# A change to a kernel

A Trainium2 kernel in raw Bass. Each change is traced through the code before it is run; then its result is given, and at the end why.

## The inputs

From the reference program:

~~~python
D_MODEL = 1024
BATCH = 1
SEQ = 1024
DEPTH = 1
DEC_BATCH = 8
DEC_SEQ = 4
PAST_LEN = 8192
PAGE_SIZE = 128
D_MIX = 2 * D_MODEL
D_SSM = D_MIX // 2
SSM_HEAD_DIM = 64
SSM_HEADS = D_SSM // SSM_HEAD_DIM
SSM_GROUPS = 2
HEADS_PER_GROUP = SSM_HEADS // SSM_GROUPS
SSM_STATE = 128
CONV_K = 4
C_CONV = D_SSM + 2 * SSM_GROUPS * SSM_STATE
SSD_CHUNK = 128
D_SG = D_MIX - D_SSM
SG_CHUNK = 128
SG_HEADS = 8
SG_HEAD_DIM = D_SG // SG_HEADS
IN_COLS = D_SSM + C_CONV + SSM_HEADS + 2 * D_SG
N_EXPERT_GROUPS = 4
EXPERTS_PER_GROUP = 8
N_EXPERTS = N_EXPERT_GROUPS * EXPERTS_PER_GROUP
TOP_K = 2
D_FF_EXPERT = D_MODEL // 2
MOE_BLOCK = 128
EPS = 1e-6
kernel_name = 'hymba_ssd_gmlp_hiermoe_step'
~~~

The reference program's inputs, by name, type and shape:

~~~text
x_prompt: float32 [1, 1024, 1024]
x_sample: float32 [8, 4, 1024]
state_conv: float32 [1, 8, 3, 1536]
state_ssm: float32 [1, 8, 2, 8, 64, 128]
norm_mix_w: float32 [1, 1024]
w_in: float32 [1, 1024, 4624]
conv_w: float32 [1, 4, 1536]
conv_b: float32 [1, 1536]
dt_bias: float32 [1, 16]
a_log: float32 [1, 16]
d_skip: float32 [1, 16]
ssm_norm_w: float32 [1, 1024]
sg_norm_w: float32 [1, 1024]
sg_w: float32 [1, 8, 128, 128]
sg_b: float32 [1, 8, 128]
w_out: float32 [1, 2048, 1024]
norm_ffn_w: float32 [1, 1024]
w_router_group: float32 [1, 1024, 4]
b_router_group: float32 [1, 4]
w_router_expert: float32 [1, 1024, 32]
b_router_expert: float32 [1, 32]
w_gate: float32 [1, 32, 1024, 512]
w_up: float32 [1, 32, 1024, 512]
w_down: float32 [1, 32, 512, 1024]
norm_final_w: float32 [1024]
~~~

## The kernel

This version passes the check below. Parts that the changes do not touch are left out, as marked.

~~~python
import math
from contextlib import ExitStack
import concourse.bass as bass
from concourse import mybir
ALU = mybir.AluOpType
ACT = mybir.ActivationFunctionType
AX = mybir.AxisListType
F32 = mybir.dt.float32
I32 = mybir.dt.int32
U32 = mybir.dt.uint32
F32R = mybir.dt.float32r
P = 128
D = 1024
KT = D // P
SEQ = 1024
DEC_B, DEC_S = 8, 4
TS = DEC_B * DEC_S
T = SEQ + TS
NT = SEQ // P
HEADS, HD, NSTATE, GROUPS = 16, 64, 128, 2
# ... lines 21 to 23 left out
E, EG, EPG = 32, 4, 8
FF = D // 2
EPS = 1e-6
MAXBLK = -(-2 * T // P) + E
MINBLK = E
WIDE = MAXBLK + MAXBLK % 2
# ... lines 30 to 35 left out
def wait(eng, sem, value):
    if not (isinstance(value, int) and value <= 0):
        eng.wait_ge(sem, value)
def then_own(eng, ins, sem, value):
    ins.then_inc(sem, 1)
    eng.wait_ge(sem, value)
def rows_of(t):
    return TS if isinstance(t, int) and t == NT else P
def split_product(nc, acc, parts_l, parts_r, start, stop):
    (lh, ll), (rh, rl) = parts_l, parts_r
    nc.tensor.matmul(acc, lh, rh, start=start, stop=False)
    nc.tensor.matmul(acc, lh, rl, start=False, stop=False)
    return nc.tensor.matmul(acc, ll, rh, start=False, stop=stop)
# ... lines 49 to 53 left out
    def after(ins):
        done(ins)
        pool.wait_ge(C["const_made"], made[0])
    def select(t, pattern, base, mult, op=ALU.is_ge, fill=0.0):
        after(nc.gpsimd.affine_select(out=t, in_=t, compare_op=op, fill=fill, base=base, pattern=pattern,
                                      channel_multiplier=mult))
# ... lines 60 to 63 left out
    for name, step, mult, op in (("le", 1, -1, ALU.is_ge), ("lt", 1, -1, ALU.is_gt), ("gt", -1, 1, ALU.is_gt)):
# ... lines 65 to 88 left out
SMALL_AT = 152320
ARENA = 203904
# ... lines 91 to 93 left out
def front(nc, A, S, C, bank):
    with ExitStack() as ctx:
        def sem(name):
            return ctx.enter_context(nc.semaphore(name))
        at = S["at"]
        used = [SMALL_AT]
        def own(name, shape, dt=F32):
            t = at(name, used[0], shape, dt)
            used[0] += -(-4 * math.prod(shape[1:]) // 32) * 32
            assert used[0] <= ARENA, (name, used[0])
            return t
# ... lines 105 to 158 left out
        def late(name, shape):
# ... lines 160 to 182 left out
        hn = [at("hn0", SMALL_AT, [P, D]), at("hn1", SMALL_AT + 7168, [P, D])]
        junk = at("junk", SMALL_AT + 11264, [P, D])
# ... lines 185 to 198 left out
        zeroed, consts_done = sem("zeroed"), sem("consts_done")
        out_stored = sem("front_out_stored")
# ... lines 201 to 240 left out
        def rows(t):
            return slice(t * P, t * P + rows_of(t))
        block = ctx.enter_context(nc.Block())
        @block.sync
        def _(sp):
            def load_w(q):
                sp.dma_start(w[q % 2][:], A["w_in_tiles"][q]).then_inc(w_loaded[q % 2], 16)
            def load_x(t):
                src = xs if t == NT else xp[rows(t), :]
# ... lines 250 to 314 left out
            for i in range(NT):
# ... lines 316 to 357 left out
                sp.dma_start(A["ssm_sample"][i], old[:]).then_inc(old_stored, 16)
# ... lines 359 to 369 left out
            sp.dma_start(A["ssm_prompt"], state[:]).then_inc(out_stored, 16)
            sp.dma_start(z_s[:], S["z"][SEQ:T, :]).then_inc(z_loaded, 16)
            def store_h(t):
                sp.wait_ge(h_ready, 2 * t + 2)
                sp.dma_start(S["h"][rows(t), :], hx[t % GROUP][0:rows_of(t), :]).then_inc(h_stored, 16)
            def store_hn(t):
                sp.wait_ge(normed, NT + 1 + t + 1)
                sp.dma_start(S["hn"][rows(t), :], hn[t % 2][0:rows_of(t), :]).then_inc(hn_stored[t % 2], 16)
# ... lines 378 to 383 left out
            for g in range(3):
                for k in range(16):
# ... lines 386 to 398 left out
                    elif k == 13:
                        sp.wait_ge(yT_stored, 16 * (NT + 1))
                        sp.dma_start(ffn_w[:], A["norm_ffn_w"][0].partition_broadcast(P)).then_inc(ffn_loaded, 16)
# ... lines 402 to 419 left out
                    if g == 2 and k == 5:
                        sp.wait_ge(vn_ready, NT + 1)
                        sp.dma_start(A["sg_v_sample"], v[NT % 2][0:TS, :]).then_inc(out_stored, 16)
# ... lines 423 to 425 left out
            for p in range(4):
                sp.dma_start(S["wgu"][:, 2 * p:2 * p + 2].rearrange("p k n f -> p (k n f)"), A["w_gate_up"][0, p]).then_inc(S["gate_up_loaded"][p], 16)
# ... lines 428 to 430 left out
            for p in range(4):
                sp.dma_start(S["wd"][:, p, :], A["w_down"][0, p * P:(p + 1) * P, :]).then_inc(S["down_loaded"][p], 16)
            sp.wait_ge(tail_stored, 16)
            sp.wait_ge(out_stored, 32)
# ... lines 435 to 439 left out
        def _(pe):
# ... lines 441 to 473 left out
            def turn(q):
# ... lines 475 to 479 left out
                for g in range(3):
# ... lines 481 to 486 left out
                    for s in range(4 if g < 2 else 1):
                        t = 4 * g + s
                        r = rows_of(t)
                        dst = bank[3 + g][:, s * P:(s + 1) * P] if t < NT else bank[5][0:TS, 384:512]
                        last = nc.tensor.transpose(dst, feat[j][:, t * P:t * P + r], C["ident"][:])
# ... lines 492 to 506 left out
                last = nc.tensor.transpose(bank[6][0:r, 32 * t:32 * t + 32], dt_raw[:, rows(t)], C["ident"][0:32, 0:32])
# ... lines 508 to 514 left out
            for q in range(3, Q_V):
# ... lines 516 to 529 left out
                if q == Q_Z + 3:
                    pe.wait_ge(seg_ready, 1)
                    acc = bank[6][0:TS, :].rearrange("p (h l) -> p h l", h=HEADS)
                    nc.tensor.matmul(acc, gt_s_r[:], seg_hs[:], start=True, stop=False)
                    nc.tensor.matmul(acc, gt_s_r[:], seg_ls[:], start=False, stop=True).then_inc(seg_psum, 1)
# ... lines 535 to 551 left out
            def turn_y(t, y_t):
                r = rows_of(t)
                pe.wait_ge(yn_ready, t + 1)
                banks = bank[3:5] if t < NT - 1 else bank[6:8]
# ... lines 556 to 564 left out
                        last = nc.tensor.transpose(banks[half][:, q * P:q * P + r], y_t[0:r, k * P:(k + 1) * P], C["ident"][0:r, 0:r])
                    last.then_inc(yT_psum, 1)
            for i in range(NT):
# ... lines 568 to 577 left out
                def sums(quarters):
                    for q in quarters:
                        if q >= 2:
                            pe.wait_ge(seg_exp, 4 * i + q)
                        acc = bank[6 + q % 2][:].rearrange("p (h l) -> p h l", h=4)
                        nc.tensor.matmul(acc, gt_r[:], seg_h[:, 4 * q:4 * q + 4, :], start=True, stop=False)
                        nc.tensor.matmul(acc, gt_r[:], seg_l[:, 4 * q:4 * q + 4, :], start=False, stop=True).then_inc(seg_psum, 1)
                def diag(hd):
# ... lines 586 to 614 left out
                if i == 0:
                    pe.wait_ge(yd_used, 2)
                    pe.wait_ge(decay_ready, 2)
                    pe.wait_ge(zeroed, 4)
# ... lines 619 to 668 left out
                        last = nc.tensor.transpose(banks[half][:, q * P:q * P + r], hn[t % 2][0:r, k * P:(k + 1) * P], C["ident"][0:r, 0:r])
# ... lines 670 to 676 left out
            def counts(g):
                pe.wait_ge(assigned, g + 1)
                acc = bank[7][:, 0:E * (GROUP + 1)].rearrange("p (t e) -> p t e", e=E)
# ... lines 680 to 743 left out
                                last = nc.tensor.transpose(bank[6 + c // 4][0:TS, (c % 4) * P:(c % 4 + 1) * P], yoT_s[:, c, :], C["ident"][:])
# ... lines 745 to 773 left out
        def _(act):
            links = [0]
            S["act_own"] = act_own, links
            def after(ins):
                links[0] += 1
                then_own(act, ins, act_own, links[0])
            def norm_stats(t):
# ... lines 781 to 784 left out
                nc.scalar.activation(stat[j][0:r, 1:2], stat[j][0:r, 0:1], ACT.Sqrt, bias=C["eps"][0:r, :],
                                     scale=1.0 / D).then_inc(rms_done, 1)
# ... lines 787 to 829 left out
            for q in range(Q_Z):
# ... lines 831 to 843 left out
                nc.scalar.activation(feat[j][:], conv[j][:], ACT.Silu, bias=cb[:, q:q + 1]).then_inc(feat_ready, 1)
                if q == 2:
                    act.wait_ge(dt_ready, 1)
                    after(nc.scalar.activation(dt_work[:, 3, :], dt_work[:, 1, :], ACT.Exp))
                    nc.scalar.activation(dt_work[:, 4, :], dt_work[:, 3, :], ACT.Ln, bias=1.0).then_inc(dt_act, 1)
# ... lines 849 to 874 left out
            def y_stats(t, y_t, dump):
# ... lines 876 to 881 left out
                nc.scalar.activation(st_y[0:r, 2:4], st_y[0:r, 0:2], ACT.Sqrt, bias=C["eps"][0:r, :], scale=2.0 / D).then_inc(y_rms, 1)
# ... lines 883 to 931 left out
            def v_stats(t):
# ... lines 933 to 940 left out
                nc.scalar.activation(st_v[t % 2][0:r, 1:2], st_v[t % 2][0:r, 0:1], ACT.Sqrt, bias=C["eps"][0:r, :], scale=1.0 / D).then_inc(v_rms, 1)
# ... lines 942 to 946 left out
            def h_stats(t):
# ... lines 948 to 951 left out
                nc.scalar.activation(st_h[0:r, 1:2], st_h[0:r, 0:1], ACT.Sqrt, bias=C["eps"][0:r, :], scale=1.0 / D).then_inc(rms_done, 1)
            def evict_hnT(t, banks):
                r = rows_of(t)
                wait(act, logits_psum, t - GROUP + 1)
                for half in range(2):
                    act.wait_ge(rowsT_psum, 2 * (NT + 1) + 2 * t + half + 1)
                    nc.scalar.copy(hnT[t % GROUP][:, 4 * half:4 * half + 4, 0:r],
                                   banks[half][:].rearrange("p (k t) -> p k t", k=4)[:, :, 0:r]).then_inc(rowsT_copied, 1)
# ... lines 960 to 975 left out
            for g in range(3):
                for k in range(16):
# ... lines 978 to 980 left out
                    if g == 0:
# ... lines 982 to 986 left out
                        if k == 8:
                            act.wait_ge(out_stored, 16)
# ... lines 989 to 1003 left out
            def high_first(pieces):
                for p in pieces:
                    act.wait_ge(S["gate_up_loaded"][p], 16)
                    ks = slice(2 * p, 2 * p + 2)
                    nc.scalar.copy(S["wgu_h"][:, ks], S["wgu"][:, ks]).then_inc(S["gu_high"], 1)
# ... lines 1009 to 1018 left out
        def _(dve):
            for j in range(2):
                nc.vector.memset(raw[j][:, 0:3], 0.0).then_inc(zeroed, 1)
# ... lines 1022 to 1026 left out
            def after(ins):
                linked(ins)
                dve.wait_ge(dve_own, links[0])
# ... lines 1030 to 1055 left out
            nc.vector.memset(state[:], 0.0).then_inc(zeroed, 1)
            nc.vector.memset(r8[:], -1.0).then_inc(zeroed, 1)
# ... lines 1058 to 1135 left out
            dve.wait_ge(zeroed, 4)
# ... lines 1137 to 1175 left out
            def evict_yT(t):
                r = rows_of(t)
                banks = bank[3:5] if t < NT - 1 else bank[6:8]
                wait(dve, yT_stored, 16 * t)
                for half in range(2):
                    ks = slice(4 * half, 4 * half + 4)
                    dve.wait_ge(yT_psum, 2 * t + half + 1)
# ... lines 1183 to 1196 left out
            for i in range(NT):
# ... lines 1198 to 1232 left out
                for g in range(GROUPS):
# ... lines 1234 to 1237 left out
                    ins = nc.vector.tensor_tensor(y[:, s], y[:, s], z[:, s], ALU.mult)
# ... lines 1239 to 1265 left out
            def finish_sg(t):
# ... lines 1267 to 1270 left out
                for q in range(2):
# ... lines 1272 to 1274 left out
                    if r == P:
                        ins = nc.vector.tensor_tensor(ysgt[:, hs, :], got, sgb[:, hs, :], ALU.add)
                    else:
                        for hh in range(4):
                            seqs = lambda s: s.rearrange("p (b s) -> p b s", s=DEC_S)
                            ins = nc.vector.tensor_tensor(seqs(ysgt[:, 4 * q + hh, 0:TS]), seqs(got[:, hh, :]),
# ... lines 1281 to 1298 left out
            def add_x(t):
# ... lines 1300 to 1302 left out
                for half in range(2):
# ... lines 1304 to 1306 left out
                    nc.vector.tensor_tensor(hx[a][0:r, s], bank[2 * a + half][0:r, :], hx[a][0:r, s], ALU.add).then_inc(h_ready, 1)
# ... lines 1308 to 1318 left out
            def settle():
                links[0] += 1
                dve.sem_inc(dve_own, 1)
            def read_logits(t, acc):
                r = rows_of(t)
                dve.wait_ge(logits_psum, t + 1)
                nc.vector.tensor_tensor(lg[0:r, t % GROUP, 0:EG + E], acc[0:r, 0:EG + E], b_router[0:r, :], ALU.add).then_inc(lg_read, 1)
# ... lines 1326 to 1377 left out
                after(nc.vector.tensor_tensor(S["gate"][:, tiles, :], top, wide(r1[:, 3, :], 2), ALU.mult))
# ... lines 1379 to 1383 left out
                after(nc.vector.tensor_tensor(S["before"][:, tiles, :], got[:, 0:GROUP, :], run[:].unsqueeze(1).to_broadcast([P, GROUP, E]), ALU.add))
                nc.vector.tensor_tensor(run[:], got[:, GROUP, :], run[:], ALU.add).then_inc(counted, 1)
            def place(g):
# ... lines 1387 to 1399 left out
                    linked(nc.vector.tensor_scalar(S["place"][:, 2 * t + k, :], C["column_no"][:], rank[:, a // 2, k:k + 1], C["token_no"][:, t, k:k + 1],
                                                   ALU.is_equal, ALU.mult))
# ... lines 1402 to 1464 left out
        def _(pool):
# ... lines 1466 to 1468 left out
            def store_turned(q, dst, col):
                j = 0 if q >= Q_V else q % 2
                pool.wait_ge(tr_free, 3 * turn_of(q) + 3)
                pool.dma_start(dst[0:SEQ, col:col + P].rearrange("(t p) c -> p t c", p=P), stage[j][:, 0:NT, :]).then_inc(stage_stored[j], 16)
                pool.dma_start(dst[SEQ:T, col:col + P], stage[j][0:TS, NT, :]).then_inc(stage_stored[j], 16)
            def segs(i):
                pool.wait_ge(seg_psum, 4 * i + 1)
                for seg, part in ((seg_h, dta_h), (seg_l, dta_l)):
                    ins = nc.gpsimd.tensor_tensor(seg[:], C["le"][:].unsqueeze(1).to_broadcast([P, HEADS, P]),
# ... lines 1478 to 1484 left out
            for q in range(Q_V - 1):
# ... lines 1486 to 1493 left out
                if q == Q_Z + 1:
                    pool.wait_ge(consts_done, N_CONSTS)
                    for seg, part in ((seg_hs, dta_h), (seg_ls, dta_l)):
                        ins = nc.gpsimd.tensor_tensor(seg[:], le_s[:].unsqueeze(1).to_broadcast([TS, HEADS, TS]),
# ... lines 1498 to 1546 left out
def experts(nc, A, S, C, bank):
    with ExitStack() as ctx:
        def sb(name, shape, dt=F32):
            return ctx.enter_context(nc.sbuf_tensor(name, shape, dt))
        def sem(name):
            return ctx.enter_context(nc.semaphore(name))
        at = S["at"]
        used = [TABLES_AT]
        def own(name, shape, dt=F32):
            t = at(name, used[0], shape, dt)
            used[0] += -(-4 * math.prod(shape[1:]) // 32) * 32
            assert used[0] <= ARENA, (name, used[0])
            return t
        N_ASG = 2 * (NT + 1)
        over = own("over", [P, E, NT + 1])
        n_blk, blk_end, row0 = own("n_blk", [P, E]), own("blk_end", [P, E]), own("row0", [P, E])
        ended = own("ended", [MAXBLK, E])
        blk_col = own("blk_col", [MAXBLK, 1])
        blk_i = own("blk_i", [1, MAXBLK + 1], I32)
# ... lines 1566 to 1573 stand in the diff
        wgu, wd, wgu_h = (S[n] for n in ("wgu", "wd", "wgu_h"))
        wgu_l = at("wgu_l", 104448, [P, KT, 2, FF], F32R)
        wd_h, wd_l = at("wd_h", 137216, [P, FF // P, D], F32R), at("wd_l", 153600, [P, FF // P, D], F32R)
        hT_h, hT_l = at("hT_h", 169984, [P, FF // P, P], F32R), at("hT_l", 172032, [P, FF // P, P], F32R)
        last_h, last_l = at("last_h", 92160, [P, FF // P, P], F32R), at("last_l", 96256, [P, FF // P, P], F32R)
        table_ready = sem("table_ready")
        chain, begun = S["dve_own"]
        blk_ready, blk_psum = sem("blk_ready"), sem("blk_psum")
        placed = sem("placed")
        zeroed, rows_psum, rows_ready = sem("zeroed"), sem("rows_psum"), sem("rows_ready")
        gate_up_loaded, down_loaded, gu_high = S["gate_up_loaded"], S["down_loaded"], S["gu_high"]
        src_ready, dst_ready, xg_loaded = sem("src_ready"), sem("dst_ready"), sem("xg_loaded")
# ... lines 1586 to 1595 stand in the diff
            eng.wait_ge(table_ready, 2)
            return eng.value_load(blk_i[0:1, MAXBLK:MAXBLK + 1], min_val=MINBLK - 3, max_val=MAXBLK - 3)
        @block.sync
        def _(sp):
            def expert(i):
                e = sp.value_load(blk_i[0:1, bass.ds(i, 1)], min_val=0, max_val=E - 1)
                return bass.ds(e, 1)
            def load_gate_up(i):
                e = expert(i)
                at = [held(sp, i * 4 + (p - 3)) for p in range(4)]
                for p in range(4):
                    wait(sp, gu_split, at[p])
                    sp.dma_start(wgu[:, 2 * p:2 * p + 2].rearrange("p k n f -> p (k n f)"), A["w_gate_up"][e, p].rearrange("e p f -> p (e f)")).then_inc(gate_up_loaded[p], 16)
            def load_down(i):
                e = expert(i)
                at = [held(sp, i * 4 + (p - 3)) for p in range(4)]
                for p in range(4):
                    wait(sp, down_split, at[p])
                    sp.dma_start(wd[:, p, :], A["w_down"][e, p * P:(p + 1) * P, :].rearrange("e p d -> p (e d)")).then_inc(down_loaded[p], 16)
            m = blocks_but_three(sp) + 1
            load_gate_up(1)
            with sp.Fori(0, m) as i:
                load_gate_up(i + 2)
# ... lines 1619 to 1669 stand in the diff
                pe.wait_ge(xg_loaded, i * 16 + 16)
                wait(pe, xT_done, i)
                for half in range(2):
                    for q in range(4):
                        last = nc.tensor.transpose(bank[4 + half][:, q * P:(q + 1) * P], xg[:, (4 * half + q) * P:(4 * half + q + 1) * P],
                                                   C["ident"][:])
# ... lines 1676 to 1691 left out
                    last = nc.tensor.transpose(bank[6][:, f * P:(f + 1) * P], hid[:, f * P:(f + 1) * P], C["ident"][:])
                last.then_inc(hT_psum, 1)
            def down(i, first=2, turn_hid_at=None):
                pe.wait_ge(hT_done, i + 1)
                parts = (hT_h, hT_l) if first == 2 else (last_h, last_l)
                wait(pe, y_done, i if first == 2 else 0)
                for f in range(FF // P):
# ... lines 1699 to 1701 left out
                    for n in range(2):
                        s = slice(n * 512, (n + 1) * 512)
                        last = split_product(nc, bank[first + n][:, :], (parts[0][:, f, :], parts[1][:, f, :]), (wd_h[:, f, s], wd_l[:, f, s]),
                                             start=(f == 0), stop=(f == FF // P - 1))
                    last.then_inc(down_used, 1)
            for a in range(N_ASG):
                if a % (2 * GROUP) == 0 and a < 4 * GROUP + 1:
                    pe.wait_ge(placed, 1 if a < 4 * GROUP else 2)
                r = P if a < 2 * NT else TS
                last = nc.tensor.matmul(bank[0][:, 0:WIDE], S["place"][0:r, a, :], in_block[0:r, a, :], start=(a == 0), stop=(a == N_ASG - 1))
# ... lines 1712 to 1717 stand in the diff
            gate_up(0)
            turn_x(1)
            turn_hid(0)
            with pe.Fori(1, m + 1) as i:
                gate_up(i)
# ... lines 1723 to 1727 left out
            down(m + 1, first=4)
        @block.scalar
        def _(act):
            def high_gate_up(i, pieces):
                for p in pieces:
                    act.wait_ge(gate_up_loaded[p], i * 16 + 16)
                    wait(act, gu_used, i * 4 + (p - 3))
                    s = slice(2 * p, 2 * p + 2)
                    nc.scalar.copy(wgu_h[:, s], wgu[:, s]).then_inc(gu_high, 1)
            def high_down(i, pieces=range(4)):
                for p in pieces:
                    act.wait_ge(down_loaded[p], i * 16 + 16)
                    wait(act, down_used, i * 4 + (p - 3))
                    nc.scalar.copy(wd_h[:, p, :], wd[:, p, :]).then_inc(down_high, 1)
            def high_x(i):
                act.wait_ge(xT_psum, i * 2 + 2)
                wait(act, gu_used, i * 4)
                nc.scalar.copy(xh[:], S["banks45"][:].rearrange("p (k t) -> p k t", k=KT)).then_inc(x_high, 1)
            def silu(i):
                act.wait_ge(gu_used, i * 4 + 4)
                wait(act, hid_ready, i)
                nc.scalar.activation(act_g[:], bank[0][:, :], ACT.Silu).then_inc(silu_done, 1)
            def high_hid(i, part=hT_h):
                act.wait_ge(hT_psum, i + 1)
                wait(act, down_used, i * 4 if part is hT_h else 0)
                nc.scalar.copy(part[:], bank[6][:].rearrange("p (k t) -> p k t", k=4)).then_inc(h_high, 1)
            high_x(0)
            m = blocks_but_three(act) + 1
            def block_of(i):
                high_gate_up(i + 1, range(3))
                silu(i)
                high_x(i + 1)
                high_gate_up(i + 1, range(3, 4))
                high_down(i)
                high_hid(i)
            block_of(0)
            with act.Fori(1, m + 1) as i:
                block_of(i)
            silu(m + 1)
            high_down(m + 1, range(2))
            high_hid(m + 1, last_h)
            high_down(m + 1, range(2, 4))
        @block.vector
        def _(dve):
            links = begun
            def after(ins):
                links[0] += 1
                then_own(dve, ins, chain, links[0])
# ... lines 1776 to 1782 left out
            def blocks_of(a0, a1):
# ... lines 1784 to 1788 left out
                nc.vector.tensor_tensor(in_block[:, a0:a1, :], C["column_no"][:, 0:WIDE].unsqueeze(1).to_broadcast([P, n, WIDE]),
                                        of_block[:, a0:a1].unsqueeze(2).to_broadcast([P, n, WIDE]), ALU.is_equal).then_inc(placed, 1)
            def place_last():
# ... lines 1792 to 1802 left out
                after(nc.vector.scalar_tensor_tensor(out=flat, in0=level[:, a0:], scalar=-float(P), in1=flat, op0=ALU.mult, op1=ALU.add))
                for a in range(2 * GROUP):
                    links[0] += 1
                    nc.vector.tensor_scalar(S["place"][:, a0 + a, :], C["column_no"][:], flat[:, a:a + 1], C["token_no"][:, 2 * GROUP + a // 2, a % 2:a % 2 + 1],
                                            ALU.is_equal, ALU.mult).then_inc(chain, 1)
            blocks_of(0, 4 * GROUP)
            place_last()
            blocks_of(4 * GROUP, N_ASG)
            nc.vector.tensor_scalar(blk_i[:, MAXBLK:], blk_end[0:1, E - 1:E], -3.0, None, ALU.add).then_inc(table_ready, 1)
            after(nc.vector.tensor_scalar(ended[:], blk_end[0:MAXBLK, :], C["row_no"][0:MAXBLK, :], None, ALU.is_le))
# ... lines 1813 to 1837 stand in the diff
                    s = slice(2 * p, 2 * p + 2)
                    nc.vector.tensor_tensor(wgu_l[:, s], wgu[:, s], wgu_h[:, s].bitcast(F32), ALU.subtract).then_inc(gu_split, 1)
            def low_x(i):
                dve.wait_ge(x_high, i + 1)
                nc.vector.tensor_tensor(xl[:], S["banks45"][:].rearrange("p (k t) -> p k t", k=KT), xh[:].bitcast(F32), ALU.subtract).then_inc(xT_done, 1)
# ... lines 1843 to 1853 left out
            low_gate_up(0, range(3, 4))
            def block_of(i, first=False):
                low_gate_up(i + 1, range(3))
                gated(i)
                low_x(i + 1)
# ... lines 1859 to 1865 stand in the diff
                block_of(i)
# ... lines 1867 to 1991 stand in the diff
        def sb(name, shape, dt=F32):
            return ctx.enter_context(nc.sbuf_tensor(name, shape, dt))
        C = {
            "ident": sb("ident", [P, P]), "eps": sb("eps", [P, 1]), "ones": sb("ones", [P, P]), "le": sb("le", [P, P]),
            "lt": sb("lt", [P, P]), "gt": sb("gt", [P, P]), "same": sb("same", [TS, TS]),
            "repeat": sb("repeat", [DEC_S, TS]),
            "expert_no": sb("expert_no", [P, E]), "row_step": sb("row_step", [P, NT + 1]),
            "row_no": sb("row_no", [P, 1]), "token_no": sb("token_no", [P, NT + 1, 2]), "column_no": sb("column_no", [P, P]),
            "const_made": ctx.enter_context(nc.semaphore("const_made")), "holder": ctx.enter_context(nc.semaphore("holder")),
        }
        S["dtk"] = sb("dtk", [P, NT + 1, 2 * HEADS])
        pair = [ctx.enter_context(nc.psum_tensor(f"bank{2 * b}and{2 * b + 1}", [P, 1024], F32)) for b in range(4)]
        bank = [pair[b // 2][:, 512 * (b % 2):512 * (b % 2 + 1)] for b in range(8)]
        S["banks23"], S["banks45"] = pair[1], pair[2]
        S["gate"] = sb("gate", [P, NT + 1, 2])
        S["hot"] = sb("hot", [P, NT + 1, 2, E])
        S["before"] = sb("before", [P, NT + 1, E])
        S["run"] = sb("run", [P, E])
        S["level"] = sb("level", [P, NT + 1, 2])
        sb("arena", [P, ARENA // 4])
        base = nc.sbuf_base - ARENA
        def at(name, offset, shape, dt=F32):
            return nc.alloc_sbuf_tensor_at(name, shape, dt, offset=base + offset)
        S["at"] = at
        S["place"] = at("place", PLACE_AT, [P, 2 * (NT + 1), P], F32R)
        S["wgu"], S["wd"] = at("wgu", 0, [P, KT, 2, FF]), at("wd", 32768, [P, FF // P, D])
# ... lines 2018 to 2031 stand in the diff
             ssm_norm_w, sg_norm_w, sg_w, sg_b, w_out, norm_ffn_w, w_router_group, b_router_group, w_router_expert,
             b_router_expert, w_gate, w_up, w_down, norm_final_w):
    w = w_in[0]
    z, xbc, u, v = w[:, :COL_X], w[:, COL_X:COL_DT], w[:, COL_U:COL_U + D], w[:, COL_U + D:]
    pairs = [part[:, i * P:(i + 1) * P] for i in range(NT) for part in (v, u)]
    columns = np.concatenate([xbc, z, *pairs], axis=1)
# ... lines 2038 to 2054 left out
def kernel(**inputs):
# ... lines 2056 to 2060 left out
    arrays, A = {}, {}
    for name, a in laid_out(_np, **inputs).items():
        arrays[f"in_{name}"] = _np.ascontiguousarray(a)
        A[name] = nc.dram_tensor(f"in_{name}", a.shape, _mybir.dt.from_np(a.dtype), kind="ExternalInput").ap()
    for name, shape in OUTPUTS.items():
        A[name] = nc.dram_tensor(f"out_{name}", shape, F32, kind="ExternalOutput").ap()
    S = {name: nc.dram_tensor(f"scratch_{name}", shape, F32, kind='Internal').ap() for name, shape in SCRATCH.items()}
# ... lines 2068 to 2076 left out
~~~

## The check

Each version is built for the chip and then run in the instruction-level simulator with its race detector on. The run must end, and the outputs must be finite and agree with the reference within bounds. A version can fail by a data race, a semaphore race, a deadlock, NaN or inf, wrong values, a read of memory that it has not written, or a refusal by the build. The simulator fills memory that was never written with NaN and refuses most reads of bytes that still belong to an earlier tile.

## Change 1, to the kernel above

~~~diff
--- before.py
+++ after.py
@@ -1566,8 +1566,11 @@
         of_expert, of_block = own("of_expert", [P, N_ASG, E]), own("of_block", [P, N_ASG])
         in_block = own("in_block", [P, N_ASG, WIDE], F32R)
         of_row_f = own("of_row_f", [P, 3, MAXBLK])
-        of_row = own("of_row", [P, 2, MAXBLK], I32)
-        src, dst = own("src", [P, 1], I32), own("dst", [P, 1], I32)
+        of_row = own("of_row", [P, MAXBLK], I32)
+        src, base, dst = own("src", [P, 1], I32), own("base", [P, 1], I32), own("dst", [P, 1], I32)
+        gate_of = own("gate_of", [P, 1])
+        hb, gate_row = at("hb", 186112, [P, D]), at("gate_row", 190208, [P, MAXBLK])
+        in_gate = at("in_gate", 182016, [P, N_ASG, WIDE])
         act_g, hid, xg = at("act_g", 49152, [P, FF]), at("hid", 51200, [P, FF]), at("xg", 53248, [P, D])
         xh, xl = at("xh_blk", 92160, [P, KT, P], F32R), at("xl_blk", 96256, [P, KT, P], F32R)
         yb = at("yb", 100352, [P, D])
@@ -1586,10 +1589,11 @@
         gu_split, gu_used = sem("gu_split"), sem("gu_used")
         down_high, down_split, down_used = sem("down_high"), sem("down_split"), sem("down_used")
         x_high, h_high = sem("xb_high"), sem("h_high")
+        row_copied, base_loaded = sem("row_copied"), S["base_loaded"]
         silu_done, hid_ready = sem("silu_done"), sem("hid_ready")
         xT_psum, xT_done = sem("xTb_psum"), sem("xTb_done")
         hT_psum, hT_done = sem("hT_psum"), sem("hT_done")
-        y_done, y_stored = sem("y_done"), sem("y_stored")
+        y_done, y_stored = sem("y_done"), S["y_stored"]
         holder = C["holder"]
         block = ctx.enter_context(nc.Block())
         def blocks_but_three(eng):
@@ -1619,51 +1623,65 @@
                 load_down(i + 1)
             load_down(m + 1)
             sp.dma_start(S["w_final"][:], A["norm_final_w"][0].partition_broadcast(P)).then_inc(S["final_loaded"][0], 16)
-            sp.wait_ge(rows_ready, 1)
-            for j in range(FIRST):
-                sp.dma_start(S["h_final"][:, j, :], S["h"][j * P:(j + 1) * P, :]).then_inc(S["final_loaded"][j], 16)
             sp.wait_ge(gu_split, m * 4 + 8)
-            for t in range(FIRST, NT + 1):
-                sp.dma_start(S["h_late"][0:rows_of(t), t - FIRST, :], S["h"][t * P:t * P + rows_of(t), :]).then_inc(S["final_loaded"][t], 16)
             sp.wait_ge(y_stored, m * 16 + 32)
             sp.sem_inc(holder, 1)
+            for t in range(NT + 1):
+                sp.dma_start(S["h_final"][0:rows_of(t), t, :], S["h"][t * P:t * P + rows_of(t), :]).then_inc(S["final_loaded"][t], 16)
         @block.gpsimd
         def _(pool):
             nc.gpsimd.memset(xg[:], 0.0).then_inc(zeroed, 1)
-            pool.wait_ge(zeroed, 1)
+            nc.gpsimd.memset(hb[:], 0.0).then_inc(zeroed, 1)
+            pool.wait_ge(zeroed, 2)
             pool.wait_ge(rows_ready, 1)
             pool.indirect_dma_start(out=xg[:], out_offset=None, in_=S["hn"],
-                                    in_offset=bass.IndirectOffsetOnAxis(ap=of_row[:, 0, 0:1], axis=0),
+                                    in_offset=bass.IndirectOffsetOnAxis(ap=of_row[:, 0:1], axis=0),
                                     bounds_check=T - 1, oob_is_err=False).then_inc(xg_loaded, 16)
             m = blocks_but_three(pool)
             def gather(i):
                 wait(pool, xg_loaded, i * 16)
-                then_own(pool, nc.gpsimd.tensor_copy(src[:], of_row[:, 0, bass.ds(i, 1)]), src_ready, i)
+                then_own(pool, nc.gpsimd.tensor_copy(src[:], of_row[:, bass.ds(i, 1)]), src_ready, i)
                 wait(pool, xT_psum, i * 2)
                 pool.sem_inc(holder, 1)
                 pool.indirect_dma_start(out=xg[:], out_offset=None, in_=S["hn"],
                                         in_offset=bass.IndirectOffsetOnAxis(ap=src[:], axis=0),
                                         bounds_check=T - 1, oob_is_err=False).then_inc(xg_loaded, 16)
-            def scatter(i):
+            def load_base(i):
+                wait(pool, base_loaded, i * 16)
+                pool.sem_inc(holder, 1)
+                then_own(pool, nc.gpsimd.tensor_copy(base[:], of_row[:, bass.ds(i, 1)]), row_copied, i * 2 + 1)
+                wait(pool, y_done, i)
+                pool.sem_inc(holder, 1)
+                then_own(pool, nc.gpsimd.tensor_copy(gate_of[:], gate_row[:, bass.ds(i, 1)]), row_copied, i * 2 + 2)
                 wait(pool, y_stored, i * 16)
-                then_own(pool, nc.gpsimd.tensor_copy(dst[:], of_row[:, 1, bass.ds(i, 1)]), dst_ready, i + 1)
+                pool.sem_inc(holder, 1)
+                pool.indirect_dma_start(out=hb[:], out_offset=None, in_=S["h"],
+                                        in_offset=bass.IndirectOffsetOnAxis(ap=base[:], axis=0),
+                                        bounds_check=T - 1, oob_is_err=False).then_inc(base_loaded, 16)
+            def scatter(i, rows=yb):
+                then_own(pool, nc.gpsimd.tensor_copy(dst[:], of_row[:, bass.ds(i, 1)]), dst_ready, i + 1)
                 pool.wait_ge(y_done, i + 1)
                 pool.sem_inc(holder, 1)
-                pool.indirect_dma_start(out=S["picked"], out_offset=bass.IndirectOffsetOnAxis(ap=dst[:], axis=0),
-                                        in_=yb[:], in_offset=None, bounds_check=2 * T - 1, oob_is_err=False).then_inc(y_stored, 16)
+                pool.indirect_dma_start(out=S["h"], out_offset=bass.IndirectOffsetOnAxis(ap=dst[:], axis=0),
+                                        in_=rows[:], in_offset=None, bounds_check=T - 1, oob_is_err=False).then_inc(y_stored, 16)
             gather(1)
+            pool.wait_ge(table_ready, 3)
+            then_own(pool, nc.gpsimd.tensor_copy(base[:], of_row[:, 0:1]), row_copied, 1)
+            then_own(pool, nc.gpsimd.tensor_copy(gate_of[:], gate_row[:, 0:1]), row_copied, 2)
+            pool.sem_inc(holder, 1)
+            pool.indirect_dma_start(out=hb[:], out_offset=None, in_=S["h"],
+                                    in_offset=bass.IndirectOffsetOnAxis(ap=base[:], axis=0),
+                                    bounds_check=T - 1, oob_is_err=False).then_inc(base_loaded, 16)
             gather(2)
             with pool.Fori(1, m + 1) as i:
                 gather(i + 2)
                 scatter(i - 1)
+                load_base(i)
             scatter(m)
+            load_base(m + 1)
             scatter(m + 1)
-            last = m + 2
-            then_own(pool, nc.gpsimd.tensor_copy(src[:], of_row[:, 1, bass.ds(last, 1)]), dst_ready, last + 1)
-            pool.wait_ge(y_done, last + 1)
-            pool.sem_inc(holder, 1)
-            pool.indirect_dma_start(out=S["picked"], out_offset=bass.IndirectOffsetOnAxis(ap=src[:], axis=0),
-                                    in_=xg[:], in_offset=None, bounds_check=2 * T - 1, oob_is_err=False).then_inc(y_stored, 16)
+            load_base(m + 2)
+            scatter(m + 2, xg)
         @block.tensor
         def _(pe):
             def turn_x(i):
@@ -1712,6 +1730,11 @@
             last.then_inc(rows_psum, 1)
             pe.wait_ge(blk_ready, 1)
             nc.tensor.matmul(bank[1][0:1, 0:MAXBLK], blk_col[:], C["ident"][0:MAXBLK, 0:MAXBLK], start=True, stop=True).then_inc(blk_psum, 1)
+            pe.wait_ge(blk_ready, 2)
+            for a in range(N_ASG):
+                r = P if a < 2 * NT else TS
+                last = nc.tensor.matmul(bank[2][:, 0:MAXBLK], S["place"][0:r, a, :].bitcast(F32), in_gate[0:r, a, 0:MAXBLK], start=(a == 0), stop=(a == N_ASG - 1))
+            last.then_inc(blk_psum, 1)
             pe.wait_ge(rows_ready, 1)
             m = blocks_but_three(pe) + 1
             turn_x(0)
@@ -1813,25 +1836,30 @@
             after(nc.vector.tensor_reduce(blk_col[:], ended[:], AX.X, ALU.add))
             nc.vector.tensor_scalar(blk_col[:], blk_col[:], float(E - 1), None, ALU.min).then_inc(blk_ready, 1)
             dve.wait_ge(rows_psum, 1)
-            signed = of_row_f[:, 1, :]
+            signed, other, number = (of_row_f[:, j, :] for j in range(3))
             after(nc.vector.tensor_copy(signed, bank[0][:, 0:MAXBLK]))
-            after(nc.vector.tensor_scalar(of_row_f[:, 2, :], signed, 0.0, float(4 * T), ALU.is_equal, ALU.mult))
-            after(nc.vector.scalar_tensor_tensor(out=of_row_f[:, 0, :], in0=signed, scalar=-1.0, in1=signed, op0=ALU.mult, op1=ALU.max))
-            after(nc.vector.scalar_tensor_tensor(out=of_row_f[:, 0, :], in0=of_row_f[:, 0, :], scalar=-1.0, in1=of_row_f[:, 2, :],
-                                                 op0=ALU.add, op1=ALU.add))
-            after(nc.vector.tensor_scalar(of_row_f[:, 2, :], signed, 0.0, float(T), ALU.is_lt, ALU.mult))
-            after(nc.vector.tensor_tensor(of_row_f[:, 1, :], of_row_f[:, 0, :], of_row_f[:, 2, :], ALU.add))
-            nc.vector.tensor_copy(of_row[:], of_row_f[:, 0:2, :]).then_inc(rows_ready, 1)
+            after(nc.vector.tensor_scalar(other, signed, 0.0, float(4 * T), ALU.is_equal, ALU.mult))
+            after(nc.vector.scalar_tensor_tensor(out=number, in0=signed, scalar=-1.0, in1=signed, op0=ALU.mult, op1=ALU.max))
+            nc.vector.scalar_tensor_tensor(out=of_row[:], in0=number, scalar=-1.0, in1=other, op0=ALU.add, op1=ALU.add).then_inc(rows_ready, 1)
             dve.wait_ge(blk_psum, 1)
             nc.vector.tensor_copy(blk_i[:, 0:MAXBLK], bank[1][0:1, 0:MAXBLK]).then_inc(table_ready, 1)
+            flat_gate = S["gate"][:].rearrange("p t k -> p (t k)")
+            nc.vector.tensor_tensor(in_gate[:], in_block[:].bitcast(F32), flat_gate.unsqueeze(2).to_broadcast([P, N_ASG, WIDE]), ALU.mult).then_inc(blk_ready, 1)
+            dve.wait_ge(rows_ready, 1)
+            after(nc.vector.tensor_scalar(other, signed, 0.0, None, ALU.is_equal))
+            after(nc.vector.tensor_tensor(other, other, signed, ALU.add))
+            after(nc.vector.reciprocal(other, other))
+            dve.wait_ge(blk_psum, 2)
+            nc.vector.tensor_tensor(gate_row[:], bank[2][:, 0:MAXBLK], other, ALU.mult).then_inc(table_ready, 1)
             def gated(i):
                 dve.wait_ge(silu_done, i + 1)
                 wait(dve, hT_psum, i)
                 nc.vector.tensor_tensor(hid[:], act_g[:], bank[1][:, :], ALU.mult).then_inc(hid_ready, 1)
-            def unload_y(i):
+            def add_h(i, rows=yb, banks=S["banks23"]):
+                dve.wait_ge(base_loaded, i * 16 + 16)
                 wait(dve, y_stored, i * 16)
                 dve.wait_ge(down_used, i * 4 + 4)
-                nc.vector.tensor_copy(yb[:], S["banks23"][:]).then_inc(y_done, 1)
+                nc.vector.scalar_tensor_tensor(out=rows[:], in0=banks[:], scalar=gate_of[:], in1=hb[:], op0=ALU.mult, op1=ALU.add).then_inc(y_done, 1)
             def low_gate_up(i, pieces):
                 for p in pieces:
                     dve.wait_ge(gu_high, i * 4 + (p + 1))
@@ -1859,7 +1887,7 @@
                 low_gate_up(i + 1, range(3, 4))
                 low_down(i)
                 if not first:
-                    unload_y(i - 1)
+                    add_h(i - 1)
                 low_hid(i)
             block_of(0, first=True)
             with dve.Fori(1, m + 1) as i:
@@ -1867,125 +1895,57 @@
             gated(m + 1)
             low_down(m + 1, range(2))
             low_hid(m + 1, (last_h, last_l))
-            unload_y(m)
+            add_h(m)
             low_down(m + 1, range(2, 4))
-            dve.wait_ge(down_used, (m + 1) * 4 + 4)
-            nc.vector.tensor_copy(xg[:], S["banks45"][:]).then_inc(y_done, 1)
-FIRST = 4
-ON_PE = [1, 3, 5, 7]
-ORDER = [8, 0, 1, 2, 3, 4, 5, 6, 7]
+            add_h(m + 1, xg, S["banks45"])
 def combine(nc, A, S, C, bank):
     with ExitStack() as ctx:
-        def sb(name, shape, dt=F32):
-            return ctx.enter_context(nc.sbuf_tensor(name, shape, dt))
         def sem(name):
             return ctx.enter_context(nc.semaphore(name))
         at = S["at"]
-        yy = [at(f"yy{t}", 49152 + 8192 * t, [P, 2, D]) for t in range(NT + 1)]
-        h = [S["h_final"][:, t, :] if t < FIRST else S["h_late"][:, t - FIRST, :] for t in range(NT + 1)]
-        w = S["w_final"]
-        junk = at("junkf", 122880, [P, D])
-        st = at("st_f", 126976, [P, NT + 1, 4])
-        diag = at("diag", 20480, [P, len(ON_PE), 2, P])
-        loaded, loaded_at = S["final_loaded"], [48, 64, 32, 32, 32, 32, 32, 32, 64]
-        out_stored = sem("out_stored")
-        summed, rms, out_ready = (sem(n) for n in ("summed", "rms", "out_ready"))
-        diag_ready, pe_summed = sem("diag_ready"), sem("pe_summed")
-        on_dve = [t for t in ORDER if t not in ON_PE]
+        h, w = S["h_final"], S["w_final"]
+        junk = at("junkf", 40960, [P, 2, D])
+        st = at("st_f", 49152, [P, NT + 1, 4])
+        out_stored, rms, out_ready = sem("out_stored"), sem("rms"), sem("out_ready")
         block = ctx.enter_context(nc.Block())
         @block.sync
         def _(sp):
-            for t in (8, 1, 0, 3, 2, 5, 4, 7, 6):
-                r = rows_of(t)
-                sp.dma_start(yy[t][0:r], S["picked"].rearrange("(k t) d -> t k d", k=2)[t * P:t * P + r]).then_inc(loaded[t], 16)
-        @block.gpsimd
-        def _(pool):
-            for n, t in enumerate(ORDER):
-                r = rows_of(t)
-                pool.wait_ge(out_ready, n + 1)
-                dst = A["y_sample"] if r == TS else A["y_prompt"][t * P:t * P + r, :]
-                pool.dma_start(dst, h[t][0:r, :]).then_inc(out_stored, 16)
-            pool.wait_ge(out_stored, 16 * (NT + 1))
-        def psum_of(t, half):
-            return bank[2 * (ON_PE.index(t) % 4) + half]
-        @block.tensor
-        def _(pe):
-            pe.wait_ge(diag_ready, 2 * len(ON_PE))
-            for n, t in enumerate(ON_PE):
-                pe.wait_ge(loaded[t], loaded_at[t])
-                for half in range(2):
-                    s = slice(half * 512, (half + 1) * 512)
-                    acc = psum_of(t, half)[:, :]
-                    nc.tensor.matmul(acc, C["ident"][:], h[t][:, s], start=True, stop=False)
-                    nc.tensor.matmul(acc, diag[:, n, 0, :], yy[t][:, 0, s], start=False, stop=False)
-                    nc.tensor.matmul(acc, diag[:, n, 1, :], yy[t][:, 1, s], start=False, stop=True).then_inc(pe_summed, 1)
+            for t in range(NT + 1):
+                sp.wait_ge(out_ready, t + 1)
+                dst = A["y_sample"] if t == NT else A["y_prompt"][t * P:t * P + P, :]
+                sp.dma_start(dst, h[0:rows_of(t), t, :]).then_inc(out_stored, 16)
+            sp.wait_ge(out_stored, 16 * (NT + 1))
         @block.scalar
         def _(act):
             act_own, links = S["act_own"]
             def after(ins):
                 links[0] += 1
                 then_own(act, ins, act_own, links[0])
-            for t in ORDER:
+            for t in range(NT + 1):
                 r = rows_of(t)
-                if t in ON_PE:
-                    for half in range(2):
-                        act.wait_ge(pe_summed, 2 * ON_PE.index(t) + half + 1)
-                        after(nc.scalar.activation(junk[:, half * 512:(half + 1) * 512], psum_of(t, half)[:, :], ACT.Square,
-                                                   accum_out=st[:, t, 2 * half:2 * half + 1]))
-                    after(nc.scalar.activation(st[:, t, 2:3], st[:, t, 2:3], ACT.Identity, bias=C["eps"][:], scale=1.0 / D))
-                    nc.scalar.activation(st[:, t, 1:2], st[:, t, 0:1], ACT.Sqrt, bias=st[:, t, 2:3], scale=1.0 / D).then_inc(rms, 1)
-                else:
-                    act.wait_ge(summed, on_dve.index(t) + 1)
-                    after(nc.scalar.activation(junk[0:r, :], h[t][0:r, :], ACT.Square, accum_out=st[0:r, t, 0:1]))
-                    nc.scalar.activation(st[0:r, t, 1:2], st[0:r, t, 0:1], ACT.Sqrt, bias=C["eps"][0:r, :], scale=1.0 / D).then_inc(rms, 1)
+                act.wait_ge(S["final_loaded"][t], 16 if t else 32)
+                after(nc.scalar.activation(junk[0:r, t % 2, :], h[0:r, t, :], ACT.Square, accum_out=st[0:r, t, 0:1]))
+                nc.scalar.activation(st[0:r, t, 1:2], st[0:r, t, 0:1], ACT.Sqrt, bias=C["eps"][0:r, :], scale=1.0 / D).then_inc(rms, 1)
         @block.vector
         def _(dve):
             dve_own, links = S["dve_own"]
             def after(ins):
                 links[0] += 1
                 then_own(dve, ins, dve_own, links[0])
-            def add(t):
+            for t in range(NT + 1):
                 r = rows_of(t)
-                dve.wait_ge(loaded[t], loaded_at[t])
-                for k in range(2):
-                    ins = nc.vector.scalar_tensor_tensor(out=h[t][0:r, :], in0=yy[t][0:r, k, :], scalar=S["gate"][0:r, t, k:k + 1],
-                                                         in1=h[t][0:r, :], op0=ALU.mult, op1=ALU.add)
-                    if k == 0:
-                        after(ins)
-                    else:
-                        ins.then_inc(summed, 1)
-            def norm(t):
-                r = rows_of(t)
-                dve.wait_ge(rms, ORDER.index(t) + 1)
-                after(nc.vector.reciprocal(st[0:r, t, 3:4], st[0:r, t, 1:2]))
-                if t in ON_PE:
-                    for half in range(2):
-                        s = slice(half * 512, (half + 1) * 512)
-                        ins = nc.vector.scalar_tensor_tensor(out=h[t][:, s], in0=psum_of(t, half)[:, :], scalar=st[:, t, 3:4], in1=w[:, s],
-                                                             op0=ALU.mult, op1=ALU.mult)
-                else:
-                    ins = nc.vector.scalar_tensor_tensor(out=h[t][0:r, :], in0=h[t][0:r, :], scalar=st[0:r, t, 3:4], in1=w[0:r, :],
-                                                         op0=ALU.mult, op1=ALU.mult)
-                ins.then_inc(out_ready, 1)
-            for n, t in enumerate(ON_PE):
-                for k in range(2):
-                    nc.vector.tensor_scalar(diag[:, n, k, :], C["ident"][:], S["gate"][:, t, k:k + 1], None, ALU.mult).then_inc(diag_ready, 1)
-            add(NT)
-            add(0)
-            norm(NT)
-            for t in range(2, NT, 2):
-                add(t)
-                norm(t - 2)
-                norm(t - 1)
-            norm(NT - 2)
-            norm(NT - 1)
+                dve.wait_ge(S["final_loaded"][t], 16 if t else 32)
+                dve.wait_ge(rms, t + 1)
+                after(nc.vector.reciprocal(st[0:r, t, 2:3], st[0:r, t, 1:2]))
+                nc.vector.scalar_tensor_tensor(out=h[0:r, t, :], in0=h[0:r, t, :], scalar=st[0:r, t, 2:3], in1=w[0:r, :],
+                                               op0=ALU.mult, op1=ALU.mult).then_inc(out_ready, 1)
 OUTPUTS = {
     "y_prompt": (SEQ, D), "y_sample": (TS, D), "conv_tail": (P, CT_N, DEC_B + 1, CONV_K - 1),
     "ssm_prompt": (NSTATE, D), "ssm_sample": (DEC_B, NSTATE, D), "sg_v_sample": (TS, D),
 }
 SCRATCH = {
     "z": (T, D), "xb": (T, D + GROUPS * NSTATE), "bct": (2 * GROUPS * NSTATE, T), "uT": (D, T), "v": (T, D), "yT": (D, T),
-    "h": (T, D), "hn": (T, D), "picked": (2 * T, D),
+    "h": (T, D), "hn": (T, D),
 }
 def program(nc, A, S):
     with ExitStack() as ctx:
@@ -2018,14 +1978,12 @@
         S["wgu_h"] = at("wgu_h", 57344, [P, KT, 2, FF], F32R)
         for name, parts in (("gate_up_loaded", 4), ("down_loaded", 4)):
             S[name] = [ctx.enter_context(nc.semaphore(f"{name}{p}")) for p in range(parts)]
-        S["gu_high"] = ctx.enter_context(nc.semaphore("gu_high"))
+        for name in ("gu_high", "y_stored", "base_loaded"):
+            S[name] = ctx.enter_context(nc.semaphore(name))
         front(nc, A, S, C, bank)
         S["w_final"] = at("w_final", 190464, [P, D])
-        S["h_final"] = at("h_final", 174080, [P, FIRST, D])
-        S["h_late"] = at("h_late", 0, [P, NT + 1 - FIRST, D])
-        late = [ctx.enter_context(nc.semaphore(f"f_loaded{t}")) for t in (4, 5, 7, 6)]
-        first = [ctx.enter_context(nc.semaphore(f"final_loaded{j}")) for j in range(FIRST)]
-        S["final_loaded"] = first + [late[0], late[1], late[3], late[2], first[1]]
+        S["h_final"] = at("h_final", 0, [P, NT + 1, D])
+        S["final_loaded"] = [ctx.enter_context(nc.semaphore(f"final_loaded{t}")) for t in range(NT + 1)]
         experts(nc, A, S, C, bank)
         combine(nc, A, S, C, bank)
 def laid_out(np, x_prompt, x_sample, state_conv, state_ssm, norm_mix_w, w_in, conv_w, conv_b, dt_bias, a_log, d_skip,
~~~

### Trace

1. Hunks in order.
 - Tables: `of_row` becomes [P, 49] and `base`, `gate_of` are added. `in_gate` is at 182016, `hb` at 186112, `gate_row` at 190208.
 - Semaphores: `row_copied` is new; `base_loaded` and `y_stored` come from S.
 - SP: the `h_final` loads move behind the last `y_stored` wait.
 - Pool: a second memset; `load_base` gathers rows of S["h"]; `scatter` writes S["h"].
 - PE: 18 matmuls into bank[2].
 - DVE: row numbers, `in_gate`, `gate_row`; `add_h` replaces `unload_y`.
 - Combine: reduced to norm and store, with `h_final` at 0, `junk` at 40960 and `st` at 49152.
 - Program: `picked` is gone, and there are nine `final_loaded` semaphores.

2. Space. MAXBLK = 17 + 32 = 49, WIDE = 50, N_ASG = 18.
 - `in_gate` is 3600 B, 182016 to 185616. `hb` runs 186112 to 190208. `gate_row` is 196 B and ends at 190404, below `w_final` at 190464.
 - `own` sizes: before, `of_row` took 416 and `src`, `dst` 64, total 480. After: 224 + 96 + 32 = 352. The tables shrink, so the `used[0] <= ARENA` assert still holds.

3. Does `hb`'s early memset or `in_gate` hit the live `place` (9216 B)? PLACE_AT and TABLES_AT are in left-out lines. The new tiles are packed 4096 B apart up to 190208, which fits a `place` ending at 182016, but no printed line confirms it. This stays open.

4. Row numbers. An unused row has signed = 0, so other = 4T, number = 0, index = 4T-1, above T-1, and it is skipped. A used row gives |signed|-1, a token. Both choices of a token now address the same row of S["h"]. One block serves one expert, so a token chosen once per expert is not repeated inside a scatter.

5. Gate row. PE sums place × in_gate = signed × gate. `in_gate` index a = 2t+k equals the flattening of "p t k -> p (t k)". The DVE multiplies by 1/(signed + (signed==0)), giving gate, or 0 on unused rows with no division by zero. Both matmul operands are fp32 (`place` is bitcast). The full 128 rows of `gate` are read, and the front writes `S["gate"][:, tiles, :]` over all partitions. PE uses only `[0:r]`.

6. Same-engine reads on DVE. `in_block` was written with only `placed` increments. Before `in_gate`, DVE waits `rows_psum` 1, which PE gives after waiting `placed` 2, so that read is ordered. `other` is rewritten after `dve.wait_ge(rows_ready, 1)`, and each link afterwards uses `after`.

7. Handshake. `blk_ready` 1 leads to `blk_psum` 1; `in_gate` makes `blk_ready` 2; the matmuls make `blk_psum` 2; `gate_row` makes `table_ready` 3. Every `table_ready` increment is from DVE, so waits for 2 still see `blk_i`. PE raises `blk_psum` 2 before it needs anything from `gate_row`, so there is no cycle. Pool's `gather(1)` needs xT_psum 2, from `turn_x(0)`, which precedes any need of `hb`.

8. Bank 2. `down(0)` overwrites it after `hT_done` 1, given by `low_hid(0)`. DVE is strict FIFO, and `gate_row`, earlier in its queue, has read bank 2. Bank 1 is read by the `blk_i` copy before PE passes `table_ready` 2. These close.

9. Pool trips, with N = blocks - 3.
 - Before the loop: base 0, `row_copied` 1 and 2, gather of `hb` makes base_loaded 16.
 - i = 1: `gather(3)`; `scatter(0)` waits y_done 1; `load_base(1)` waits base_loaded 16, y_done 1, y_stored 16.
 - Middle i: `load_base(i)` waits y_stored 16i, so scatters 0 to i-1 have landed before h is gathered again. This matters because a token appears in two blocks.
 - End: scatters m, m+1, m+2 with m = N, making N+3. Bases 0 to N+2 are all issued. `row_copied` is 2i+1 and 2i+2 throughout.

10. `scatter` lost its own `y_stored` wait before rewriting `dst`. Does scatter i-1 still read it? `load_base(i)` always precedes `scatter(i)` and waits y_stored 16i, which replaces it. At most one scatter and one base gather are in flight, so partial counts cannot mix, as the Trainium skill's DMA page requires of shared semaphores.

11. `hb` and `gate_of` are replaced only after y_done i, i.e. after `add_h(i-1)`. `add_h(i)` waits base_loaded 16i+16, issued after the `gate_of` copy completed. `scatter(i)` waits y_done i+1, hence the gather of h is complete before h is written.

12. Deadlock test: `add_h(i-1)` in DVE block i needs base i-1, issued in pool trip i-1 with nothing later required. `gather(i+2)` needs `turn_x(i+1)`, whose data was gathered in trip i-1. PE's y_done pattern is unchanged. No cycle is visible.

13. `add_h` has one PSUM input, one SBUF tensor and a [P,1] SBUF scalar; this is legal for VectorE. It spans two banks, as the old copy did. The final call writes `xg` after down_used shows PE past its last transposes.

14. Stale rows: `hb` and `xg` are zeroed first, and `pool.wait_ge(zeroed, 2)` covers both. Skipped rows keep finite data.

15. SP: its m is N+1, so y_stored m*16+32 = 16(N+3), all scatters. Only then is h reloaded to 0..36864 over `wgu` and `wd`; every split of those precedes the last y_done. `final_loaded[0]` totals 32, and combine waits 32 there and 16 elsewhere.

16. Combine. `junk` (40960 to 49152) and `st` lie beyond `h_final` and over dead tiles. ACT squares, `rms` t+1 follows, then DVE overwrites h. SP stores after out_ready and waits 144. The removed PE, Pool and `diag` work leaves no waiter.

17. Semaphores: two are now held through front, one more `final_loaded` exists, and combine uses three fewer. Front's full count is left out.

18. Weighing: the riskiest access is the gather of S["h"] against the preceding scatter, closed by `wait(pool, y_stored, i * 16)` in `load_base`. The remaining doubt is the hidden PLACE_AT against `in_gate` and `hb`. The forecast is a pass.

Verdict before the run: it passes the check (chance of passing: 82 in 100).

### Result

The version passed the check. It also gave the right result on a Trainium2 chip.

## Why change 1 passed

A near version failed with a data race:

~~~text
RaceCondition: Single-core race (core 0)
READ(gate_row_8900) without proper synchronization with prior op WRITE(gate_row_8900) which is DVE instruction #785, but this READ is only synchronized with DVE instructions through #781.
Prior Instruction I-9953 : DVE TensorTensor wait:S[blk_psum]>=2 out=[dt.float32@gate_row_8900_set:[[49, 128], [1, 49]]] in=[dt.float32@bank2and3_set:[[1024, 128], [1, 49]], dt.float32@of_row_f_8893_set+49:[[147, 128], [1, 49]]] op=AluOpType.mult  update:S[table_ready]++1
Current Instruction I-9158 :  PL TensorCopy wait:S[row_copied]>=1 out=[dt.float32@gate_of_8898_set:[[1, 128], [1, 1]]] in=[dt.float32@gate_row_8900_set:[[49, 128], [1, 1]]]  update:S[row_copied]++1
~~~

From that version to this one:

~~~diff
--- before.py
+++ after.py
@@ -1666,5 +1666,5 @@
                                         in_=rows[:], in_offset=None, bounds_check=T - 1, oob_is_err=False).then_inc(y_stored, 16)
             gather(1)
-            pool.wait_ge(table_ready, 2)
+            pool.wait_ge(table_ready, 3)
             then_own(pool, nc.gpsimd.tensor_copy(base[:], of_row[:, 0:1]), row_copied, 1)
             then_own(pool, nc.gpsimd.tensor_copy(gate_of[:], gate_row[:, 0:1]), row_copied, 2)
~~~

The fragile place is Pool's first read of `gate_row`, in `nc.gpsimd.tensor_copy(gate_of[:], gate_row[:, 0:1])`. DVE writes that tile late: it makes `in_gate`, PE runs its matmuls into `bank[2]` and raises `blk_psum` to 2, and DVE then multiplies and raises `table_ready`. The increments in order are the block count (1), the `blk_i` copy (2) and the `gate_row` product (3). `pool.wait_ge(table_ready, 3)` is therefore the first wait that includes the product.

The near version waited for 2, which the `blk_i` copy already meets. Its message names the pair: I-9953, the DVE TensorTensor that writes `gate_row`, and I-9158, Pool's TensorCopy into `gate_of`, ordered with DVE only through #781 while the write is #785. The wait on `row_copied>=1` orders Pool's own copies, not DVE. The rule comes from the code and the message: where the order rests on the semaphore that the producing instruction raises, as here on `table_ready`, the wait must reach the count that this instruction gives. The skill's overview adds that engines run in parallel and synchronise only through semaphores, so a stale gate could reach block 0 on a chip too (near version on a chip: not run).

Later `gate_row` reads follow in Pool's program after that wait. Reuse of `S["h"]` is kept by `wait(pool, y_stored, i * 16)` in `load_base`.

The trace in hindsight. The forecast was right. Step 7 came closest to the decisive point: it counted that `gate_row` makes `table_ready` 3, but never quoted Pool's wait for 3 as the line that protects the first `gate_row` read. Step 9 began the Pool trips after that wait, and step 18 named the `S["h"]` gather as the riskiest access, a real risk that its line closes. Step 3 rested on the unprinted PLACE_AT and TABLES_AT, and step 17 on the unprinted semaphore count of `front`; the build and the simulator and chip passes settle that both allow this version, without showing the values.

To carry over. When a change adds a late-computed table to an existing ready semaphore, count the increments in order and check that the first reader on another engine waits for the new table's own increment, not an earlier one.
